# A change to a kernel

A Trainium2 kernel in raw Bass. Each change is traced through the code before it is run; then its result is given, and at the end why.

## The inputs

From the reference program:

~~~python
D_MODEL = 1024
BATCH = 1
SEQ = 256
DEPTH = 2
MLA_HEADS = 8
MLA_NOPE = 64
MLA_ROPE = 32
MLA_V = 64
MLA_Q_RANK = 384
MLA_KV_RANK = 256
DIFF_HEADS = 4
DIFF_HD = 64
DIFF_VD = 2 * DIFF_HD
CONV_CH = 512
CONV_K = 31
D_FF = 2816
FFN_CONV_K = 3
ROPE_THETA = 10000.0
Q_BLOCK = 128
NORM_EPS = 1e-6
N_BRANCH = 3
N_MOD = 6
DIFF_Q_COLS = DIFF_HEADS * 2 * DIFF_HD
DIFF_V_COLS = DIFF_HEADS * DIFF_VD
CONV_COLS = 2 * CONV_CH
GATE_COLS = N_BRANCH * D_MODEL
IN_SIZES = (MLA_Q_RANK, MLA_KV_RANK, MLA_ROPE, DIFF_Q_COLS, DIFF_Q_COLS, DIFF_V_COLS, CONV_COLS, GATE_COLS)
IN_COLS = sum(IN_SIZES)
kernel_name = 'hybrid_mla_diffattn_conformer_convffn_adaln'
~~~

The reference program's inputs, by name, type and shape:

~~~text
x: float32 [1, 256, 1024]
c: float32 [1, 1024]
positions: int32 [1, 256]
ada_w: float32 [2, 1024, 6144]
ada_b: float32 [2, 6144]
norm1_g: float32 [2, 1024]
w_in: float32 [2, 1024, 6304]
q_norm_g: float32 [2, 384]
w_uq: float32 [2, 384, 768]
kv_norm_g: float32 [2, 256]
w_ukv: float32 [2, 256, 1024]
w_out_mla: float32 [2, 512, 1024]
diff_lambda: float32 [2, 4, 64]
diff_subln_g: float32 [2, 128]
w_out_diff: float32 [2, 512, 1024]
conv_dw_w: float32 [2, 31, 512]
conv_dw_b: float32 [2, 512]
conv_ln_g: float32 [2, 512]
conv_ln_b: float32 [2, 512]
w_out_conv: float32 [2, 512, 1024]
w_o: float32 [2, 1024, 1024]
norm2_g: float32 [2, 1024]
w_up: float32 [2, 1024, 5632]
ffn_conv_w: float32 [2, 3, 5632]
ffn_conv_b: float32 [2, 5632]
w_down: float32 [2, 2816, 1024]
final_g: float32 [1024]
~~~

## The kernel

This version passes the check below. Parts that the changes do not touch are left out, as marked.

~~~python
import math
from contextlib import ExitStack
import concourse.bass as bass
import numpy as np
from concourse import mybir
F32 = mybir.dt.float32
F32R = mybir.dt.float32r
BF16 = mybir.dt.bfloat16
I32 = mybir.dt.int32
ALU = mybir.AluOpType
ACT = mybir.ActivationFunctionType
AX = mybir.AxisListType
P = 128
LAYERS, D, T = 2, 1024, 256
DT = D // P
HEADS_M, NOPE, ROPE, QR, KVR = 8, 64, 32, 384, 256
QT, KVT = QR // P, KVR // P
HEADS_D, HD = 4, 64
CONV_CH, TAPS = 512, 31
CT = CONV_CH // P
FF, FTAPS = 2816, 3
FT = FF // P
EPS = 1e-6
SCALE_M = 1.0 / math.sqrt(NOPE + ROPE)
SCALE_D = 1.0 / math.sqrt(HD)
MASKED = -1e30
COL_K_ROPE = QR + KVR
COL_DQ = COL_K_ROPE + 2 * ROPE
COL_DK = COL_DQ + 2 * HEADS_D * HD
COL_DV = COL_DK + 2 * HEADS_D * HD
COL_CONV_A = COL_DV + 2 * HEADS_D * HD
COL_CONV_G = COL_CONV_A + CONV_CH
COL_GATE = COL_CONV_G + CONV_CH
LAT = 0
DIFF = LAT + 3
MLA = DIFF + 5 * 2
OUTS = MLA + 5 * 4
WO = OUTS + 6
UP = WO + 4
DOWN = UP + 2 * FF // 256
CHUNKS = DOWN + FT // 2
RAW = 4
SLOT = 2048
UP_LOOPS = 4
assert CHUNKS % RAW == 0 and LAYERS == 2
GROUPS = 4
PB_DIFF, PB_MLA, PB_OUTS, PB_WO, PB_UP = 4, 12, 32, 44, 48
PB_USES = PB_UP + 22
TR_USES = ["TD0", "TD1", "TD2", "TD3", "TM0A", "TM0B", "TM1A", "TM1B", "TM2A", "TM2B",
           "TM3A", "TM3B"]
OB_USES = ["V0", "PD0", "V1", "PD1", "PD2", "PD3", "PM0", "PM1", "PM2", "PM3"]
ST_USES = ["N1", "LAT", "SUB0", "SPREAD0", "SUB1", "SPREAD1", "LNS", "LNQ", "N2"]
SC_USES = ["D0", "D1", "D2", "D3", "M0", "M1", "M2", "M3"]
ROPED = ["Rq0", "Rk0", "Rq1", "Rk1", "RM0", "RM1", "RM2", "RM3"]
SCORES_AT = {6: "D0", 8: "D1", 11: "D2", 13: "D3", 16: "M0", 21: "M1", 26: "M2", 31: "M3"}
TRANSPOSE_AT = {8: "TD0", 10: "TD1", 13: "TD2", 15: "TD3", 18: "TM0A", 19: "TM0B", 23: "TM1A", 24: "TM1B",
                28: "TM2A", 29: "TM2B", 33: "TM3A", 34: "TM3B"}
VALUES_AT = {9: "PD0", 11: "PD1", 14: "PD2", 16: "PD3", 21: "PM0", 26: "PM1", 31: "PM2", 35: "PM3"}
ROTATE_AT = {4: ["Rq0"], 5: ["Rk0"], 7: ["Rkr"], 9: ["Rq1"], 10: ["Rk1"], 15: ["RM0"], 20: ["RM1"], 25: ["RM2"],
             30: ["RM3"]}
STATS_AT = {3: "LAT", 17: "SUB0", 19: "SPREAD0", 22: "SUB1", 24: "SPREAD1", 27: "LNS", 29: "LNQ"}
TAPS_AT = {8 + i: (0, 1 + 30 * i // 9, 1 + 30 * (i + 1) // 9) for i in range(9)}
TAPS_AT.update({17 + i: (1, 1 + 3 * i, 4 + 3 * i) for i in range(10)})
ADA_PART = 4
ADA_PARTS = [2, 3, 4, 5]
ADA_ONCE, ADA_GAP, ADA_CHUNKS = 8, 12, 16
ADA_STEPS = [1, 4, 7, 10, 14, 18, 22, 25] + [None] * 8
ADA_LOADS = [n + 1 for n in ADA_STEPS[:ADA_ONCE]] + [None] * 4 + [39, 40, 42, 41]
ADA_BUF = [0] * ADA_GAP + [1, 2, 3, 0] * 2
ADA_EVICT_AT = {12: 0, 29: 1, UP + 4 * UP_LOOPS: 3}
ADA_REDUCE_AT = {12: 0, 29: 1, 39: 2, UP + 4 * UP_LOOPS + 1: 3}
assert len(ADA_STEPS) == ADA_CHUNKS and UP + 4 * UP_LOOPS == 59
LATE_Q = 2
LATE_LOADS, LATE_STEPS = [28, 30, 34, 36], [28, 29, 29, 29, 33, 33, 35, 35]
SUM_PARTS = [0, 1, 3]
SUM_STEPS = [66, 67, 67, 68, 69, 70, 70, 71, 72, 73, 73, 73]
SUM_LOADS = [59, 60, 61, 62, 70, 71, 71, 72, 73, 74, 74, 75]
SUM_BUF = [1, 2, 3, 0] * 3
SUM_REDUCE_AT = {69: 0, 72: 1, 74: 2}
def ada_loads(l, a):
    late = 4 * (a >= ADA_CHUNKS)
    if ADA_BUF[a]:
        return l * 5 + 1 + late
    return a + 1 if a < ADA_ONCE else l * 5 + 9 + late
def sum_loads(b):
    return (1 if SUM_BUF[b] else 9) + b // 4 + 1
def ada_order(l, q):
    return {0: l * 7 + 1, 1: 2, 2: l * 6 + 3, 3: l * 6 + 4}[q]
def ada_evicts(l, q):
    return {0: l * 3 + 1, 1: 2, 3: l * 2 + 3}[q]
def ada_done(l, q):
    return {0: l * 12 + 4, 1: 8, 3: l * 8 + 12}[q]
V_N1, V_N2, V_ADAB, V_QG, V_KVG, V_CB, V_LNG, V_LNB, V_SUB, V_FB = 0, 8, 16, 64, 67, 69, 73, 77, 81, 82
ROWS_A = V_FB + 2 * FT
V_CW = ROWS_A
ROWS_B = TAPS * CT
V_FW = V_CW + ROWS_B
V_LAM = V_FW + FTAPS * 2 * FT
NV = V_LAM + 2
C_ID, C_INV, C_LAM = 0, 128, 130
C_MASK = C_LAM + 2 * LAYERS
NC_CONST = C_MASK + 384
TWO_PI_1, TWO_PI_2 = 6.28125, 0.0019350051879882812
TWO_PI_3 = 2 * math.pi - TWO_PI_1 - TWO_PI_2
ROUND = 1.5 * 2.0**23
def constants():
# ... lines 107 to 112 left out
    c[:, C_INV] = np.tile(np.concatenate([-inv(HD), inv(HD)]), 2)
    turn = np.concatenate([-inv(ROPE), inv(ROPE)])
    c[NOPE:NOPE + 2 * ROPE, C_INV + 1] = np.tile(turn, 2)
# ... lines 116 to 120 left out
V_LINKS_UP = 14
FREE = 1
VEC_LOADS, VEC_FIRST = 13, 3
def chunk_size(n):
    if n == LAT + 2:
        return DT * (P + 2 * ROPE)
    if MLA <= n < OUTS and (n - MLA) % 5 == 0:
        return QT * 256
    if MLA <= n < OUTS and (n - MLA) % 5 == 2:
        return KVT * 256
    return SLOT
def gate_of(n):
    p, r = divmod(n - MLA, 5)
    return 3 * p + (1, 3, 4).index(r) if MLA <= n < OUTS and r in (1, 3, 4) else None
# ... lines 135 to 149 left out
    def __init__(self, eng, sem):
        self.eng, self.sem, self.n, self.base = eng, sem, 0, 0
    def link(self, ins, behind=0):
        ins.then_inc(self.sem, 1)
        self.n += 1
        self.eng.wait_ge(self.sem, self.base + self.n - behind)
def trunk_kernel(nc, x, c, positions, ada_w, ada_b, norm1_g, w_in, q_norm_g, w_uq, kv_norm_g, w_ukv, w_out_mla,
# ... lines 157 to 159 left out
    with stack:
        def sb(name, shape, dt=F32, where=stack):
            return where.enter_context(nc.sbuf_tensor(name, shape, dt))
        def bank(name):
            return stack.enter_context(nc.psum_tensor(name, [P, 512], F32))
        def sem(name):
            return stack.enter_context(nc.semaphore(name))
# ... lines 167 to 183 left out
        ones = sb("ones", [P, P])
# ... lines 185 to 187 left out
        vec_all = sb("vec_all", [P, LAYERS, NV])
# ... lines 189 to 191 left out
        mod = sb("mod", [P, 6 * DT])
# ... lines 193 to 218 left out
        G = sb("G", [P, 24, T], F32, mix)
# ... lines 220 to 237 left out
        W = sb("W", [P, 2, 384], F32, heads)
# ... lines 239 to 252 left out
        E = flat_xn[:, 0:768].rearrange("p (m s) -> p m s", m=2)
        vD = [flat_xn[:, 768 + i * 512:768 + (i + 1) * 512].rearrange("p (k t) -> p k t", k=2) for i in range(2)]
        PT = [PT0, flat_xn[:, 1024:1024 + 384]]
# ... lines 256 to 267 left out
        sums = [ups[:, i:i + 2, :, :].rearrange("p a k t -> p (a k t)") for i in (0, 2)]
# ... lines 269 to 273 left out
        PB = [bank("PB0"), bank("PB1")]
        SC = [bank("SC0"), bank("SC1")]
        TR = bank("TR")
        OB = bank("OB")
        ST = bank("ST")
        MI = bank("MI")
        DN = [SC[0], SC[1], TR, OB]
        OUT = [PB, SC]
# ... lines 282 to 288 left out
        st_full, st_read = sem("st_full"), sem("st_read")
        mi_full, mi_read = sem("mi_full"), sem("mi_read")
# ... lines 291 to 293 left out
        ada_sum = sem("ada_summed")
# ... lines 295 to 328 left out
        def load_vectors(eng, some, done):
            for at, q, v in some:
                eng.dma_start(rows[at:at + v.shape[0], q:8:4, :], v).then_inc(done, 16)
        block = stack.enter_context(nc.Block())
        @block.sync
        def _(sp):
# ... lines 335 to 345 left out
            def load(l, n, r=0):
# ... lines 347 to 351 left out
                else:
# ... lines 353 to 355 left out
                    else:
                        sp.wait_ge(ob_full, l * len(OB_USES) + count)
                if n < LAT + 2:
                    src = in_v[l, :, :, n * 256:(n + 1) * 256]
# ... lines 360 to 384 left out
                k, w = src.shape[-2], src.shape[-1]
                sp.dma_start(raw[s][:, 0:k * w].rearrange("p (k c) -> p k c", k=k), src).then_inc(raw_in[s], 16)
            def load_ada(l, a):
                part, i = ADA_PARTS[a // ADA_PART % len(ADA_PARTS)], a % ADA_PART
# ... lines 389 to 392 left out
                elif a:
                    sp.wait_ge(ada_sum, 2 * (a - ADA_CHUNKS + 9))
                if a < ADA_CHUNKS:
                    src = ada_v[:, bass.ds(l * DT + 2 * i, 2), 1024 * part:1024 * (part + 1)]
# ... lines 397 to 399 left out
                b = ADA_BUF[a]
                sp.dma_start(ada[b][:, :, :], src).then_inc(ada_in[b], 16)
            sp.dma_start(xn[:, :, :].rearrange("p (a k) t -> p a (k t)", a=2),
                         x[0, :, :].rearrange("(a p) d -> p a d", p=P)).then_inc(s_x, 16)
# ... lines 404 to 415 left out
            def load_sum(b):
                part, i = SUM_PARTS[b // ADA_PART], b % ADA_PART
                if b < ADA_PART:
                    sp.wait_ge(ada_used, ADA_ONCE + b + 1)
                else:
                    sp.wait_ge(ada_sum, 2 * (b - 3))
                at = SUM_BUF[b]
                sp.dma_start(ada[at][:, :, :],
                             ada_v[:, (LAYERS - 1) * DT + 2 * i:(LAYERS - 1) * DT + 2 * i + 2,
                                   1024 * part:1024 * (part + 1)]).then_inc(ada_in[at], 16)
            def load_late(l, i):
                part = ADA_PARTS[LATE_Q]
                if i == 1 and l == 0:
                    sp.wait_ge(ada_used, ADA_ONCE)
                sp.dma_start(late_ws[i][:, :, :],
                             ada_v[:, l * DT + 2 * i:l * DT + 2 * i + 2, 1024 * part:1024 * (part + 1)]).then_inc(late_in[i], 16)
# ... lines 432 to 449 left out
            def swap_halves(l, i, which):
                if l or i:
                    sp.wait_ge(sc_full, l * len(SC_USES) + 2 * i)
                u = PB_DIFF + 4 * i + (which == "k")
                sp.wait_ge(pb_read[u % 2], FREE + l * (PB_USES // 2) + u // 2 + 1)
                src, dst = {"q": (qraw, qD), "k": (kraw, kD)}[which]
                half = HD // 2
                for at in range(0, P, HD):
                    for to, of in ((at, at + half), (at + half, at)):
                        sp.dma_start(dst[to:to + half, :, :], src[of:of + half, :, :]).then_inc(halves_in[which], 16)
# ... lines 460 to 505 left out
        def _(act):
# ... lines 507 to 512 left out
            def evict_first(l):
                act.activation(vec_all[:, l, 0:V_QG], SC[0][:, l * V_QG:(l + 1) * V_QG], ACT.Copy).then_inc(s_vt, 1)
            def evict_rest(l):
                act.wait_ge(s_vtr_rest, l + 1)
                for at, count, b in ((V_QG, ROWS_A - V_QG, V_QG), (V_CW, ROWS_B, P), (V_FW, 4 * FT, 2 * P),
                                     (V_FW + 4 * FT, 2 * FT, 3 * P)):
                    ins = act.activation(vec_all[:, l, at:at + count], SC[l][:, b:b + count], ACT.Copy)
                ins.then_inc(s_vt_rest, 1)
            def ada_evict(count):
                act.wait_ge(ada_used, count)
                act.activation(ada_rows[:, :], MI[:, :], ACT.Copy).then_inc(ada_out, 1)
            def ada_evict_at(l, n):
                q = ADA_EVICT_AT.get(n)
                if q is None:
                    return
                if q == 1:
                    if l < LAYERS - 1:
                        ada_evict(ada_done(l, q))
                else:
                    ada_evict(ada_done(l, q))
            def squares(l, which):
                for k in range(DT):
                    if which == 0:
                        act.wait_ge(x_ready, l * DT + k + 1)
                    elif k % 2 == 0:
                        u = PB_WO + k // 2
                        act.wait_ge(pb_read[u % 2], FREE + l * (PB_USES // 2) + u // 2 + 1)
                    act.activation(buf[:, k, :], xT[:, k, :], ACT.Square).then_inc(sq_ready, 1)
            def tables():
                act.wait_ge(s_ang, 1)
                act.wait_ge(s_ones, 1)
                act.activation(turns[:, :, :], ang[:, :, :], ACT.Abs).then_inc(s_abs, 1)
                act.activation(sin[:, 0, :], ang[:, 0, :], ACT.Sin)
                act.activation(turnM[96:128, :], ang[96:128, 1, :], ACT.Sin)
                act.wait_ge(s_abs, 1)
                act.activation(cos[:, 0, :], turns[:, 0, :], ACT.Sin, bias=half_pi[:, :], scale=-1.0)
                act.activation(turnM[0:96, :], turns[0:96, 1, :], ACT.Sin, bias=half_pi[0:96, :],
                               scale=-1.0).then_inc(s_table, 1)
            def high(l, n, r=0):
                s, size = n % RAW, chunk_size(n)
                act.wait_ge(raw_in[s], (l * (CHUNKS // RAW) + n // RAW + 1 + r) * 16)
                act.activation(wH[s][:, 0:size], raw[s][:, 0:size], ACT.Copy).then_inc(w_hi, 1)
            def full(l, u, r=0):
                act.wait_ge(pb_full, l * PB_USES + u + 1 + 4 * r)
                return PB[u % 2]
            def st_done(l, use):
                act.wait_ge(st_full, l * len(ST_USES) + ST_USES.index(use) + 1)
            def root(l, which):
                act.wait_ge(st_full, l * len(ST_USES) + ST_USES.index(("N1", "N2")[which]) + 1)
                act.activation(rdev[:, 0:T], ST[:, 0:T], ACT.Sqrt, bias=eps[:, :], scale=1.0 / D).then_inc(st_read, 1)
                if l + which:
                    tanh_again(l, which)
            def tanh_again(l, which):
                act.wait_ge(touched, FREE + 2 * l + which)
                act.activation(touch[:, :], eps[:, :], ACT.Tanh).then_inc(touched, 1)
            def shifted(l, which, some=range(DT)):
                for k in some:
                    act.wait_ge(xn_ready, l * 2 * DT + which * DT + k + 1)
                    shift = mod[:, 3 * which * DT + k:3 * which * DT + k + 1]
                    act.activation(hH[:, k, :], xn[:, k, :], ACT.Identity, bias=shift).then_inc(h_hi, 1)
            def exps(l, use):
                act.wait_ge(nb_ready, l * len(SC_USES) + SC_USES.index(use) + 1)
                for m in range(2):
                    for b, (lo, hi) in enumerate(((0, 128), (128, 384))):
                        i = 2 * m + b
                        ins = act.activation(E[:, m, lo:hi], SC[m][:, lo:hi], ACT.Exp, bias=nmax[:, i:i + 1],
                                             accum_out=esum[:, i:i + 1])
                ins.then_inc(e_ready, 1)
# ... lines 581 to 681 left out
            def up_step(l, n, r=0):
                i, b = divmod(n - UP, 2)
                ada_evict_at(l, n)
                if b == 1:
                    high(l, n + 2, r)
                    act.wait_ge(pb_read[0], FREE + l * (PB_USES // 2) + (PB_UP + n - UP) // 2 + 1 + 2 * r)
                    act.activation(th[:, :, :].rearrange("p k t -> p (k t)"), ca[:, :, :].rearrange("p k t -> p (k t)"),
                                   ACT.Tanh, scale=0.5).then_inc(th_ready, 1)
                pb = full(l, PB_UP + n - UP, r)
                dst = (ca, cb)[b]
                act.wait_ge(gy_ready, FREE + l * (FT // 2) + i + 2 * r)
                for t in range(2):
                    col = b * FT + 2 * i + t
# ... lines 695 to 700 left out
                if b == 1:
                    act.wait_ge(gy_ready, FREE + l * (FT // 2) + i + 1 + 2 * r)
                    act.activation(gH[:, bass.ds(2 * i + 4 * r, 2), :].rearrange("p k t -> p (k t)"),
                                   gy[:, :, :].rearrange("p k t -> p (k t)"), ACT.Copy).then_inc(g_hi, 1)
            def group_evict(g):
                act.wait_ge(pre_used, g + 1)
                act.activation(ada_rows[:, :], MI[:, :], ACT.Copy).then_inc(pre_out, 1)
            squares(0, 0)
            act.wait_ge(s_vtr, 1 + LAYERS)
# ... lines 710 to 755 left out
            act.wait_ge(fin_sums, 1)
            act.activation(rdev[:, 0:4], ST[:, 0:4], ACT.Sqrt, bias=eps[:, :], scale=1.0 / D).then_inc(fin_root, 1)
            act.wait_ge(fin_rms, 1)
            for a in range(2):
# ... lines 760 to 763 left out
        def _(dve):
# ... lines 765 to 774 left out
            dve.tensor_copy(c_act[:, 0, :], MI[:, 0:DT])
            dve.tensor_copy(fin_g[:, :], MI[:, DT:2 * DT]).then_inc(s_vt, 1)
            dve.wait_ge(s_cth, 1)
            dve.wait_ge(s_vt, 1)
# ... lines 779 to 783 left out
            def ada_end(part, order, source, apart=1):
                dve.wait_ge(mi_full, order)
                dve.tensor_tensor(mod[:, part * DT:(part + 1) * DT], MI[:, 0:apart * DT:apart],
                                  source[:, V_ADAB + part * DT:V_ADAB + (part + 1) * DT], ALU.add).then_inc(mi_read, 1)
            dve.wait_ge(s_cst, 16)
            for l in range(LAYERS):
                dve.tensor_copy(vec_all[:, l, V_LAM:V_LAM + 2], cst[:, C_LAM + 2 * l:C_LAM + 2 * l + 2])
            def lam_sums():
                dve.wait_ge(s_lam, 16)
                for m in range(LAYERS):
                    ins = dve.tensor_tensor(lam_p[:, m, :, :], lam_in[:, m, 0::2, :], lam_in[:, m, 1::2, :], ALU.mult)
                link(ins)
                dve.tensor_reduce(lam_s[:, :, :], lam_p[:, :, :, :], AX.X, ALU.add).then_inc(s_lame, 1)
            def lam_end():
                dve.wait_ge(s_lamx, 1)
                link(dve.tensor_tensor(lamb[:, 0, :], lam_s[:, :, 1], lam_s[:, :, 0], ALU.subtract))
                link(dve.tensor_tensor(lamb[:, 1, :], lamb[:, 0, :], vec_all[:, :, V_LAM], ALU.subtract))
                link(dve.tensor_copy(lam_now[:, :], lamb[:, 1, 0:1]))
            def low(l, n, r=0):
                s, size = n % RAW, chunk_size(n)
                dve.wait_ge(w_hi, l * CHUNKS + n + 1 + 4 * r)
                dve.tensor_tensor(wL[s][:, 0:size], raw[s][:, 0:size], wH[s][:, 0:size].bitcast(F32),
                                  ALU.subtract).then_inc(w_lo[s], 1)
            def flat(t):
                return t.rearrange("p k t -> p (k t)")
            def group_norm(g):
                parts = lambda t: t.rearrange("p (a k) -> p a k", a=2)
                dve.wait_ge(pre_full, g + 1)
                dve.tensor_tensor(parts(mod[:, 0:2 * DT])[:, :, 2 * g:2 * g + 2], parts(OB[:, 8 * g:8 * g + 8:2]),
                                  parts(vec_all[:, 0, V_ADAB:V_ADAB + 2 * DT])[:, :, 2 * g:2 * g + 2],
                                  ALU.add).then_inc(pre_read, 1)
                dve.wait_ge(pre_read, g + 1)
                dve.scalar_tensor_tensor(gs[:, 0, 2 * g:2 * g + 2], mod[:, DT + 2 * g:DT + 2 * g + 2], 1.0,
                                         vec_all[:, 0, V_N1 + 2 * g:V_N1 + 2 * g + 2], ALU.add, ALU.mult).then_inc(scale_ready, 1)
                dve.wait_ge(scale_ready, g + 1)
                for k in (2 * g, 2 * g + 1):
                    dve.scalar_tensor_tensor(xn[:, k, :], xT[:, k, :], gs[:, 0, k:k + 1], rdev[:, 0:T], ALU.mult,
                                             ALU.mult).then_inc(xn_ready, 1)
            def group_low(g):
                for k in (2 * g, 2 * g + 1):
                    dve.wait_ge(h_hi, k + 1)
                    dve.scalar_tensor_tensor(hL[:, k, :], xn[:, k, :], mod[:, k:k + 1], hH[:, k, :].bitcast(F32), ALU.add,
                                             ALU.subtract).then_inc(h_lo, 1)
            def norm(l, which):
                dve.wait_ge(st_read, FREE + l * len(ST_USES) + (1, 9)[which])
                link(dve.reciprocal(rdev[:, 0:T], rdev[:, 0:T]))
                for k in range(DT + 2):
                    if k < DT:
                        dve.scalar_tensor_tensor(xn[:, k, :], xT[:, k, :], gs[:, which, k:k + 1], rdev[:, 0:T], ALU.mult,
                                                 ALU.mult).then_inc(xn_ready, 1)
                    if k >= 2:
                        j = k - 2
                        dve.wait_ge(h_hi, l * 2 * DT + which * DT + j + 1)
                        dve.scalar_tensor_tensor(hL[:, j, :], xn[:, j, :], mod[:, 3 * which * DT + j:3 * which * DT + j + 1],
                                                 hH[:, j, :].bitcast(F32), ALU.add, ALU.subtract).then_inc(h_lo, 1)
            def rope(l, use):
                i = int(use[2]) if use[1] != "k" or use[2] != "r" else 0
# ... lines 841 to 844 left out
                else:
                    src, u = (qraw, kraw)[use[1] == "k"], PB_DIFF + 4 * i + (use[1] == "k")
                dve.wait_ge(pb_read[u % 2], FREE + l * (PB_USES // 2) + u // 2 + 1)
                if use == "Rkr":
                    dve.tensor_tensor(kM[64:96, 0, :], krope[64:96, :], turnM[64:96, :], ALU.mult)
# ... lines 850 to 863 left out
                link(dve.tensor_tensor(dst[:, :, :], dst[:, :, :], s, ALU.mult))
                dve.tensor_tensor(dst[:, :, :], dst[:, :, :], rot_s[:, :, :], ALU.add).then_inc(roped, 1)
                dve.wait_ge(roped, l * 8 + ROPED.index(use) + 1)
            def row_max(l, use):
                dve.wait_ge(sc_full, l * len(SC_USES) + SC_USES.index(use) + 1)
                for m in range(2):
                    for b, (lo, hi) in enumerate(((0, 128), (128, 384))):
                        i = 2 * m + b
                        ins = dve.tensor_reduce(nmax[:, i:i + 1], SC[m][:, lo:hi], AX.X, ALU.max, negate=True)
                ins.then_inc(nb_ready, 1)
            def weights(l, use):
                dve.wait_ge(e_ready, FREE + l * len(SC_USES) + SC_USES.index(use) + 1)
                before = {"D0": None, "M0": "TD3"}.get(use, f"TD{int(use[1]) - 1}" if use[0] == "D" else f"TM{int(use[1]) - 1}B")
                if before:
                    dve.wait_ge(tr_full, l * len(TR_USES) + TR_USES.index(before) + 1)
                link(dve.reciprocal(rsum[:, :], esum[:, :]))
                if use[0] == "D":
# ... lines 881 to 892 left out
            def taps(pair, k0, k1):
                for k in range(TAPS - 1 - k0, TAPS - 1 - k1, -1):
                    for t in (2 * pair, 2 * pair + 1):
                        ins = dve.scalar_tensor_tensor(cv[:, t, :], up_pad[:, t, k:k + T],
                                                       vec[:, V_CW + k * CT + t:V_CW + k * CT + t + 1], cv[:, t, :],
                                                       ALU.mult, ALU.add)
                        if (pair, k, t) == (1, 0, CT - 1):
                            ins.then_inc(conv_done, 1)
                        else:
                            link(ins, behind=1)
            def latent_low(l, p):
                dve.wait_ge(o_hi, l * 4 + p + 1)
                dve.tensor_tensor(oAL[:, p, :], OB[:, 0:T], oAH[:, p, :].bitcast(F32), ALU.subtract).then_inc(ob_read, 1)
            def merged_low(l, n):
                for i in range(2 * (n - WO + 2), 2 * (n - WO + 2) + 2):
                    dve.wait_ge(m_hi, l * 4 + i + 1)
                    dve.scalar_tensor_tensor(flat(hL[:, 2 * i:2 * i + 2, :]), flat(buf[:, 2 * i:2 * i + 2, :]), 0.5,
                                             flat(hH[:, 2 * i:2 * i + 2, :]).bitcast(F32), ALU.mult,
                                             ALU.subtract).then_inc(m_lo, 1)
            def mixer_step(l, n):
# ... lines 913 to 926 left out
                if n in (DIFF + 4, DIFF + 9):
                    i = (n - DIFF) // 5
                    u = PB_DIFF + 4 * i + 3
                    dve.wait_ge(pb_read[0], FREE + l * (PB_USES // 2) + (u - 1) // 2 + 1)
                    dve.wait_ge(pb_full, l * PB_USES + u + 1)
                    dve.scalar_tensor_tensor(up_pad[:, 2 * i:2 * i + 2, TAPS - 1:], cth[:, :, :], 1.0,
                                             PB[1][:, :].rearrange("p (k t) -> p k t", k=2), ALU.add,
                                             ALU.mult).then_inc(pb_read[1], 1)
                    dve.wait_ge(pb_read[1], FREE + l * (PB_USES // 2) + u // 2 + 1)
                    for t in (2 * i, 2 * i + 1):
                        ins = dve.tensor_scalar(cv[:, t, :], up_pad[:, t, TAPS - 1:],
# ... lines 938 to 946 left out
                if n == 4:
                    dve.wait_ge(st_read, FREE + l * len(ST_USES) + 2)
                    link(dve.reciprocal(rdev[:, :], rdev[:, :]))
                    for k in range(QT + KVT):
# ... lines 951 to 960 left out
                if n in (18, 23):
                    i = (18, 23).index(n)
                    dve.wait_ge(st_read, FREE + l * len(ST_USES) + 3 + 2 * i)
                    link(dve.reciprocal(rtok[:, :], rtok[:, :]))
                    dve.tensor_tensor(rdev[:, :].rearrange("p (j t) -> p j t", j=4),
                                      ident.unsqueeze(1).broadcast_to([P, 4, P]),
                                      rtok[:, 0:8:2].unsqueeze(2).broadcast_to([P, 4, P]), ALU.mult).then_inc(sub_diag, 1)
                if n in (20, 25):
                    i = (20, 25).index(n)
                    dve.wait_ge(st_full, l * len(ST_USES) + 4 + 2 * i)
                    dve.scalar_tensor_tensor(flat(oBq[:, 2 * i:2 * i + 2, :]), flat(oB[:, 2 * i:2 * i + 2, :]), sub_g[:, :],
                                             ST[:, :], ALU.mult, ALU.mult).then_inc(st_read, 1)
                if n in (22, 27):
                    i = (22, 27).index(n)
# ... lines 975 to 979 left out
                if n == 27:
                    dve.wait_ge(st_full, l * len(ST_USES) + 7)
                    dve.tensor_scalar(rdev[:, 0:T], ST[:, 0:T], -1.0 / CONV_CH, None, ALU.mult).then_inc(st_read, 1)
                    dve.wait_ge(st_read, FREE + l * len(ST_USES) + 7)
                    dve.wait_ge(conv_done, l + 1)
                    for k in range(0, CT, 2):
# ... lines 986 to 988 left out
                if n == 30:
                    dve.wait_ge(st_read, FREE + l * len(ST_USES) + 8)
                    link(dve.reciprocal(rdev[:, 0:T], rdev[:, 0:T]))
                    for t in range(CT):
# ... lines 993 to 1005 left out
                if n >= OUTS:
                    b, half = divmod(n - OUTS, 2)
                    for u in range(2):
# ... lines 1009 to 1014 left out
                        to = dst if b == 0 else flat(xn[:, 2 * i:2 * i + 2, :])
                        dve.scalar_tensor_tensor(to, g, 1.0, PB[use % 2][:, :], ALU.add, ALU.mult).then_inc(pb_read[use % 2], 1)
                        if b:
                            dve.wait_ge(pb_read[use % 2], FREE + l * (PB_USES // 2) + use // 2 + 1)
                            ins = dve.tensor_tensor(dst, dst, to, ALU.add)
                            if b == 2:
# ... lines 1021 to 1045 left out
                            to = late_sum
                        ins = dve.scalar_tensor_tensor(to, w, c, old, ALU.mult, ALU.add)
                    ins.then_inc(late_added, 1)
            def ada_work(l, n):
                late_steps(l, n)
                for at, q in ADA_REDUCE_AT.items():
                    if at + 1 == n and q == 1:
                        if l < LAYERS - 1:
                            ada_end(ADA_PARTS[q], ada_order(l, q), vec)
                    elif at + 1 == n:
                        ada_end(ADA_PARTS[q], ada_order(l, q), vec, 2 if q == LATE_Q else 1)
                        if q == 2:
                            dve.wait_ge(mi_read, ada_order(l, q))
                            link(dve.scalar_tensor_tensor(gs[:, 1, :], mod[:, 4 * DT:5 * DT], 1.0, vec[:, V_N2:V_N2 + DT],
                                                          ALU.add, ALU.mult))
            def ada_sums(l, n):
                steps = [b for b in range(len(SUM_STEPS)) if SUM_STEPS[b] == n]
                ends = [j for at, j in SUM_REDUCE_AT.items() if at + 1 == n]
                if not steps + ends:
                    return
                if l < LAYERS - 1:
                    for j in ends:
                        dve.wait_ge(mi_full, 5 + j)
                        dve.tensor_tensor(mod[:, SUM_PARTS[j] * DT:(SUM_PARTS[j] + 1) * DT], MI[:, 0:2 * DT:2],
                                          vec_all[:, LAYERS - 1, V_ADAB + SUM_PARTS[j] * DT:V_ADAB + (SUM_PARTS[j] + 1) * DT],
                                          ALU.add).then_inc(mi_read, 1)
                    for b in steps:
                        part, i = divmod(b, ADA_PART)
                        acc = sums[part % 2]
                        dve.wait_ge(ada_in[SUM_BUF[b]], 16 * sum_loads(b))
                        for k in range(2):
                            w, c = ada[SUM_BUF[b]][:, k, :], c_col[:, 2 * i + k, 0:1]
                            if i + k == 0:
                                if part == 2:
                                    dve.wait_ge(mi_full, 5)
                                ins = dve.tensor_scalar(acc, w, c, None, ALU.mult)
                            else:
                                dve.wait_ge(ada_sum, 2 * b + k)
                                ins = dve.scalar_tensor_tensor(acc, w, c, acc, ALU.mult, ALU.add)
                            ins.then_inc(ada_sum, 1)
            def up_step(l, n, r=0):
# ... lines 1087 to 1102 left out
                ins.then_inc(pb_read[u % 2], 1)
                dve.wait_ge(pb_read[u % 2], FREE + l * (PB_USES // 2) + u // 2 + 1 + 2 * r)
                if b == 1:
                    dve.scalar_tensor_tensor(flat(gy[:, :, :]), flat(gy[:, :, :]), 0.5, flat(cb[:, :, :]), ALU.mult,
# ... lines 1107 to 1113 left out
            def add_down(l, k):
                if k == 0:
                    dve.wait_ge(mi_read, l * 6 + 4)
                if k == DT - 2:
                    dve.wait_ge(down_used, RAW + (l + 1) * (FT // 2))
                elif k % 2 == 0:
                    dve.wait_ge(down_done, l * 3 + k // 2 + 1)
                dve.scalar_tensor_tensor(xT[:, k, :], DN[k // 2][:, (k % 2) * T:(k % 2 + 1) * T],
                                         mod[:, 5 * DT + k:5 * DT + k + 1], xT[:, k, :], ALU.mult,
                                         ALU.add).then_inc(x_ready, 1)
            def flush_vectors(l):
                if l == 0:
                    dve.wait_ge(s_vt_rest, LAYERS)
                link(dve.tensor_copy(vec[:, :], vec_all[:, l, :]))
                dve.tensor_scalar_mul(vec[:, V_CW:V_CW + ROWS_B], vec[:, V_CW:V_CW + ROWS_B], 0.5)
                dve.tensor_scalar_mul(half_b[:, :], vec[:, V_LNB:V_LNB + CT], 0.5)
                link(dve.tensor_scalar(sub_g[:, :], vec[:, V_SUB:V_SUB + 1], vec[:, V_LAM + 1:V_LAM + 2], None, ALU.mult))
                if l == 0:
                    return
                dve.tensor_copy(lam_now[:, :], lamb[:, 1, l:l + 1])
                dve.wait_ge(mi_read, l * 7)
                link(dve.scalar_tensor_tensor(gs[:, 0, :], mod[:, DT:2 * DT], 1.0, vec[:, V_N1:V_N1 + DT], ALU.add, ALU.mult))
            dve.wait_ge(st_read, FREE + 1)
            dve.reciprocal(rdev[:, 0:T], rdev[:, 0:T]).then_inc(rms_ready, 1)
            dve.wait_ge(s_vt, 1 + LAYERS)
            dve.wait_ge(rms_ready, 1)
            group_norm(0)
            low(0, 0)
            group_low(0)
            group_norm(1)
            group_low(1)
            low(0, 1)
            group_norm(2)
            group_low(2)
            group_norm(3)
            group_low(3)
            for l in range(LAYERS):
                if l:
                    flush_vectors(l)
                    norm(l, 0)
                for n in range(WO):
                    mixer_step(l, n)
                for n in range(WO, UP):
                    low(l, n + 2)
                    ada_work(l, n)
                    u = PB_WO + n - WO
                    dve.wait_ge(pb_full, l * PB_USES + u + 1)
                    for t in range(2):
                        k = 2 * (n - WO) + t
                        ins = dve.scalar_tensor_tensor(xT[:, k, :], PB[u % 2][:, t * T:(t + 1) * T],
                                                       mod[:, 2 * DT + k:2 * DT + k + 1], xT[:, k, :], ALU.mult, ALU.add)
                    ins.then_inc(pb_read[u % 2], 1)
                norm(l, 1)
                ahead = chain.n
                chain.n = 0
                with dve.Fori(0, UP_LOOPS) as r:
# ... lines 1170 to 1202 left out
        def _(pe):
            def after(s, count):
                pe.wait_ge(s, count)
            after(s_cst, 16)
            after(s_cvec, 32)
            pe.transpose(MI[:, 0:2 * DT], rows[0:2 * DT, 8, :], ident[0:2 * DT, 0:2 * DT]).then_inc(s_vtr, 1)
            after(s_x, 16)
            x_rows = xn[:, :, :].rearrange("p (a k) t -> p a (k t)", a=2)
# ... lines 1211 to 1221 left out
            def turn_rest(l):
                after(s_vec_rest, 16 * (VEC_LOADS - VEC_FIRST))
                for q, count in enumerate((ROWS_A, ROWS_B, 4 * FT, 2 * FT)):
                    ins = pe.transpose(SC[l][:, q * P:q * P + count], rows[0:count, 4 * l + q, :], ident[0:count, 0:count])
                ins.then_inc(s_vtr_rest, 1)
            after(s_ones, 1)
            after(s_vt, 1)
            def ada_products(src, i):
                for k in range(2):
                    for half in range(2):
                        q = 2 * k + half
                        ins = pe.matmul(MI[32 * q:32 * q + 32, :], c_col[:, 2 * i + k, :],
                                        src[:, k, half * 512:(half + 1) * 512], start=(i == 0), stop=(i == ADA_PART - 1),
                                        tile_position=(0, 32 * q), skip_group_check=True)
                ins.then_inc(ada_used, 1)
            def reduce_sums(j):
                after(mi_read, 4 + j)
                after(ada_sum, 2 * ADA_PART * (j + 1))
                for m in range(DT):
                    ins = pe.matmul(MI[:, 2 * m:2 * m + 2], sums[j % 2][:, m * P:(m + 1) * P], ones[:, 0:2], start=True,
                                    stop=True, skip_group_check=True)
                ins.then_inc(mi_full, 1)
            def reduce_late(l):
                after(mi_read, l * 6 + LATE_Q)
                after(late_added, 8 * (l + 1))
                for m in range(DT):
                    ins = pe.matmul(MI[:, 2 * m:2 * m + 2], late_sum[:, m * P:(m + 1) * P], ones[:, 0:2], start=True, stop=True,
                                    skip_group_check=True)
                ins.then_inc(mi_full, 1)
            def reduce_ada(evicts):
                after(ada_out, evicts)
                for m in range(4):
                    ins = pe.matmul(MI[:, m:DT:4], ada_rows[:, m * P:(m + 1) * P], halves[:, :], start=True, stop=True,
                                    skip_group_check=True)
                ins.then_inc(mi_full, 1)
            def norm_sum(l, which):
                after(st_read, FREE + l * len(ST_USES) + ST_USES.index(("N1", "N2")[which]))
                for k in range(DT):
                    after(sq_ready, l * 2 * DT + which * DT + k + 1)
                    ins = pe.matmul(ST[:, 0:T], ones[:, :], buf[:, k, :], start=(k == 0), stop=(k == DT - 1))
                ins.then_inc(st_full, 1)
            after(s_silu, 1)
            def split_ready(l, n, r=0):
                after(w_lo[n % RAW], l * (CHUNKS // RAW) + n // RAW + 1 + r)
                return wH[n % RAW], wL[n % RAW]
            def pb_free(l, u, r=0):
                after(pb_read[u % 2], FREE + l * (PB_USES // 2) + u // 2 + 2 * r)
                return PB[u % 2]
            def free(l, s, uses, use):
                after(s, FREE + l * len(uses) + uses.index(use))
            def blocks(out, wh, wl, at, m, kt, xh, xl, first=True, last=True):
                for k in range(kt):
                    a, b = at(wh, k), at(wl, k)
                    pe.matmul(out, a, xh(k), start=first and k == 0, stop=False, skip_group_check=True)
                    pe.matmul(out, a, xl(k), start=False, stop=False, skip_group_check=True)
                    ins = pe.matmul(out, b, xh(k), start=False, stop=last and k == kt - 1, skip_group_check=True)
                return ins
            def cols(width, c0, m):
                return lambda w, k: w[:, k * width + c0:k * width + c0 + m]
            def pair(pb, wh, wl, width, c0, kt, xh, xl, ready=None):
                if ready is not None:
                    return abreast(pb, wh, wl, width, c0, kt, xh, xl, ready)
                for t in range(2):
                    ins = blocks(pb[:, t * T:(t + 1) * T], wh, wl, cols(width, c0 + t * P, P), P, kt, xh, xl)
                return ins
            def abreast(pb, wh, wl, width, c0, kt, xh, xl, ready):
                for k in range(kt):
                    after(*ready(k))
                    for t in range(2):
                        out, at = pb[:, t * T:(t + 1) * T], cols(width, c0 + t * P, P)
                        a, b = at(wh, k), at(wl, k)
                        pe.matmul(out, a, xh(k), start=k == 0 and t == 0, stop=False, skip_group_check=True)
                        pe.matmul(out, a, xl(k), start=False, stop=False, skip_group_check=True)
                        ins = pe.matmul(out, b, xh(k), start=False, stop=k == kt - 1, skip_group_check=True)
                return ins
            hh, hl = (lambda k: hH[:, k, :]), (lambda k: hL[:, k, :])
            def statistic(l, use):
# ... lines 1299 to 1312 left out
                elif use in ("SPREAD0", "SPREAD1"):
                    after(sub_diag, l * 2 + int(use[6]) + 1)
                    free(l, st_read, ST_USES, use)
                    pe.matmul(ST[:, :], ones[:, :], rdev[:, :], start=True, stop=True).then_inc(st_full, 1)
                    return
                elif use == "LNS":
# ... lines 1319 to 1328 left out
            def group_products(g, h):
                after(ada_pre_in[2 * g + h], 16)
                for q in range(4):
                    ins = pe.matmul(MI[32 * q:32 * q + 32, :], c_col[:, 4 * h + q, :], ada_pre[:, 2 * g + h, q, :],
                                    start=(h == 0), stop=(h == 1), tile_position=(0, 32 * q), skip_group_check=True)
                if h == 1:
                    ins.then_inc(pre_used, 1)
            def collect(g):
                after(pre_out, g + 1)
                for m in range(4):
                    at = 8 * g + 2 * m
                    ins = pe.matmul(OB[:, at:at + 2], ada_rows[:, m * P:(m + 1) * P], ones[:, 0:2], start=True, stop=True,
                                    skip_group_check=True)
                ins.then_inc(pre_full, 1)
            def first_chunk(n, g):
                wh, wl = split_ready(0, n)
                for k in (2 * g, 2 * g + 1):
                    after(h_lo, k + 1)
                    for t in range(2):
                        out, at = PB[n][:, t * T:(t + 1) * T], cols(256, t * P, P)
                        pe.matmul(out, at(wh, k), hh(k), start=k == 0 and t == 0, stop=False, skip_group_check=True)
                        pe.matmul(out, at(wh, k), hl(k), start=False, stop=False, skip_group_check=True)
                        ins = pe.matmul(out, at(wl, k), hh(k), start=False, stop=k == DT - 1, skip_group_check=True)
                if g == GROUPS - 1:
                    ins.then_inc(pb_full, 1)
            def h_part(l, which):
                return lambda k: (h_lo, l * 2 * DT + which * DT + k + 1)
            def diagonal(s):
                return s.rearrange("p (b c) -> p b c", b=3)[:, 0::2, :]
# ... lines 1358 to 1398 left out
                    else:
                        q, k = ([s[:, m, :] for m in range(2)] for s in (qM, kM))
                    for m in range(2):
                        pe.matmul(SC[m][:, 0:128], q[m][:, 0:P], k[m][:, 0:P], start=True, stop=False, skip_group_check=True)
                    for m in range(2):
                        pe.matmul(SC[m][:, 128:384], q[m][:, P:T], k[m][:, :], start=False, stop=False, skip_group_check=True)
                    for m in range(2):
                        ins = pe.matmul(diagonal(SC[m][:, 0:384]), identb[:, :], diagonal(maskb[:, :]), start=False,
                                        stop=True, skip_group_check=True)
                    ins.then_inc(sc_full, 1)
            def ada_step(l, a):
                b = ADA_BUF[a]
                after(ada_in[b], ada_loads(l, a) * 16)
                if a % ADA_PART == 0:
                    if l or a:
                        after(mi_read, l * 6 + a // ADA_PART if a < ADA_CHUNKS else 7)
                ada_products(ada[b], a % ADA_PART)
            def ada_at(l, n):
                q = ADA_REDUCE_AT.get(n)
                if q == 1:
                    if l < LAYERS - 1:
                        reduce_ada(ada_evicts(l, q))
                elif q == LATE_Q:
                    reduce_late(l)
                elif q is not None:
                    reduce_ada(ada_evicts(l, q))
                if n in SUM_REDUCE_AT:
                    if l < LAYERS - 1:
                        reduce_sums(SUM_REDUCE_AT[n])
                a = ADA_STEPS.index(n) if n in ADA_STEPS else None
                if a is not None:
                    if l < LAYERS - 1:
                        ada_step(l, a)
# ... lines 1432 to 1544 left out
                    ada_at(l, n)
                    if n == UP - 1:
                        norm_sum(l, 1)
                        for a in range(ADA_GAP, ADA_CHUNKS):
                            ada_step(l, a)
                for r in range(UP_LOOPS):
                    for j in range(4):
                        chunk(l, UP + j, r)
                for n in range(UP + 4 * UP_LOOPS, CHUNKS):
                    chunk(l, n)
                    ada_at(l, n)
                if l < LAYERS - 1:
                    norm_sum(l + 1, 0)
                    for a in range(ADA_CHUNKS, ADA_CHUNKS + ADA_PART):
                        ada_step(l, a)
            def turned(k):
                after(fin_y, k + 1)
                for a in range(2):
                    ins = pe.transpose(OUT[a][k // 4][:, (k % 4) * P:(k % 4 + 1) * P], fin[:, k, a * P:(a + 1) * P], ident)
                    if k % 4 == 3:
                        ins.then_inc(out_turned, 1)
            def squares_turned(k, first=False, last=False):
                for a in range(2):
                    ins = pe.matmul(ST[:, 2 * a:2 * a + 2], buf[:, k, a * P:(a + 1) * P], ones[:, 0:2],
                                    start=first and a == 0, stop=last, skip_group_check=True)
                return ins
            for k in range(DT - 2):
                turned(k)
            after(fin_sum, 1)
            squares_turned(0, first=True)
            for k in range(DT - 2, DT):
# ... lines 1576 to 1580 left out
_INS = ["x", "c", "positions", "ada_w", "ada_b", "norm1_g", "w_in", "q_norm_g", "w_uq", "kv_norm_g", "w_ukv", "w_out_mla",
        "diff_lambda", "diff_subln_g", "w_out_diff", "conv_dw_w", "conv_dw_b", "conv_ln_g", "conv_ln_b", "w_out_conv",
        "w_o", "norm2_g", "w_up", "ffn_conv_w", "ffn_conv_b", "w_down", "final_g"]
def kernel(**inputs):
# ... lines 1585 to 1588 left out
    for name in _INS + ["consts"]:
# ... lines 1590 to 1603 left out
        args.append(nc.dram_tensor(f"in_{name}", a.shape, mybir.dt.from_np(a.dtype), kind="ExternalInput").ap())
    out = nc.dram_tensor("out_0", (1, T, D), F32, kind="ExternalOutput").ap()
# ... lines 1606 to 1609 left out
~~~

## The check

Each version is built for the chip and then run in the instruction-level simulator with its race detector on. The run must end, and the outputs must be finite and agree with the reference within bounds. A version can fail by a data race, a semaphore race, a deadlock, NaN or inf, wrong values, a read of memory that it has not written, or a refusal by the build. The simulator fills memory that was never written with NaN and refuses most reads of bytes that still belong to an earlier tile.

## Change 1, to the kernel above

~~~diff
--- before.py
+++ after.py
@@ -76,7 +76,8 @@
 SUM_STEPS = [66, 67, 67, 68, 69, 70, 70, 71, 72, 73, 73, 73]
 SUM_LOADS = [59, 60, 61, 62, 70, 71, 71, 72, 73, 74, 74, 75]
 SUM_BUF = [1, 2, 3, 0] * 3
-SUM_REDUCE_AT = {69: 0, 72: 1, 74: 2}
+SUM_REDUCE_AT = {69: 0, 72: 1}
+SUM_LAST = 2
 def ada_loads(l, a):
     late = 4 * (a >= ADA_CHUNKS)
     if ADA_BUF[a]:
@@ -1058,6 +1059,12 @@
                             dve.wait_ge(mi_read, ada_order(l, q))
                             link(dve.scalar_tensor_tensor(gs[:, 1, :], mod[:, 4 * DT:5 * DT], 1.0, vec[:, V_N2:V_N2 + DT],
                                                           ALU.add, ALU.mult))
+            def sum_end(j):
+                src = ST[:, T:T + 2 * DT:2] if j == SUM_LAST else MI[:, 0:2 * DT:2]
+                dve.wait_ge(mi_full, 5 + j)
+                dve.tensor_tensor(mod[:, SUM_PARTS[j] * DT:(SUM_PARTS[j] + 1) * DT], src,
+                                  vec_all[:, LAYERS - 1, V_ADAB + SUM_PARTS[j] * DT:V_ADAB + (SUM_PARTS[j] + 1) * DT],
+                                  ALU.add).then_inc(mi_read, 1)
             def ada_sums(l, n):
                 steps = [b for b in range(len(SUM_STEPS)) if SUM_STEPS[b] == n]
                 ends = [j for at, j in SUM_REDUCE_AT.items() if at + 1 == n]
@@ -1065,10 +1072,7 @@
                     return
                 if l < LAYERS - 1:
                     for j in ends:
-                        dve.wait_ge(mi_full, 5 + j)
-                        dve.tensor_tensor(mod[:, SUM_PARTS[j] * DT:(SUM_PARTS[j] + 1) * DT], MI[:, 0:2 * DT:2],
-                                          vec_all[:, LAYERS - 1, V_ADAB + SUM_PARTS[j] * DT:V_ADAB + (SUM_PARTS[j] + 1) * DT],
-                                          ALU.add).then_inc(mi_read, 1)
+                        sum_end(j)
                     for b in steps:
                         part, i = divmod(b, ADA_PART)
                         acc = sums[part % 2]
@@ -1131,7 +1135,7 @@
                 if l == 0:
                     return
                 dve.tensor_copy(lam_now[:, :], lamb[:, 1, l:l + 1])
-                dve.wait_ge(mi_read, l * 7)
+                dve.wait_ge(mi_read, l * 7 - 1)
                 link(dve.scalar_tensor_tensor(gs[:, 0, :], mod[:, DT:2 * DT], 1.0, vec[:, V_N1:V_N1 + DT], ALU.add, ALU.mult))
             dve.wait_ge(st_read, FREE + 1)
             dve.reciprocal(rdev[:, 0:T], rdev[:, 0:T]).then_inc(rms_ready, 1)
@@ -1151,6 +1155,7 @@
                 if l:
                     flush_vectors(l)
                     norm(l, 0)
+                    sum_end(SUM_LAST)
                 for n in range(WO):
                     mixer_step(l, n)
                 for n in range(WO, UP):
@@ -1235,10 +1240,14 @@
                                         tile_position=(0, 32 * q), skip_group_check=True)
                 ins.then_inc(ada_used, 1)
             def reduce_sums(j):
-                after(mi_read, 4 + j)
+                where, at = (ST, T) if j == SUM_LAST else (MI, 0)
+                if j < SUM_LAST:
+                    after(mi_read, 4 + j)
+                else:
+                    after(st_read, FREE + len(ST_USES) + 1)
                 after(ada_sum, 2 * ADA_PART * (j + 1))
                 for m in range(DT):
-                    ins = pe.matmul(MI[:, 2 * m:2 * m + 2], sums[j % 2][:, m * P:(m + 1) * P], ones[:, 0:2], start=True,
+                    ins = pe.matmul(where[:, at + 2 * m:at + 2 * m + 2], sums[j % 2][:, m * P:(m + 1) * P], ones[:, 0:2], start=True,
                                     stop=True, skip_group_check=True)
                 ins.then_inc(mi_full, 1)
             def reduce_late(l):
@@ -1411,7 +1420,7 @@
                 after(ada_in[b], ada_loads(l, a) * 16)
                 if a % ADA_PART == 0:
                     if l or a:
-                        after(mi_read, l * 6 + a // ADA_PART if a < ADA_CHUNKS else 7)
+                        after(mi_read, l * 6 + a // ADA_PART if a < ADA_CHUNKS else 6)
                 ada_products(ada[b], a % ADA_PART)
             def ada_at(l, n):
                 q = ADA_REDUCE_AT.get(n)
@@ -1557,6 +1566,7 @@
                     norm_sum(l + 1, 0)
                     for a in range(ADA_CHUNKS, ADA_CHUNKS + ADA_PART):
                         ada_step(l, a)
+                    reduce_sums(SUM_LAST)
             def turned(k):
                 after(fin_y, k + 1)
                 for a in range(2):
~~~

### Trace

1. The hunks in order.
 - `SUM_REDUCE_AT` loses `74: 2`, and `SUM_LAST = 2` is new.
 - VectorE gains `sum_end(j)`. It reads `MI[:, 0:16:2]`, or `ST[:, T:T+16:2]` for j = 2, waits `mi_full >= 5 + j`, writes `mod` part `SUM_PARTS[j]` and increments `mi_read`.
 - `ada_sums` calls it instead of the inline code.
 - `flush_vectors` waits `mi_read` 6 instead of 7 (l = 1).
 - `sum_end(SUM_LAST)` follows `norm(l, 0)` when l is 1.
 - `reduce_sums` takes bank ST from column 256 for j = 2 and waits `st_read` instead of `mi_read`.
 - `ada_step` for a = 16 waits `mi_read` 6 instead of 7.
 - TensorE calls `reduce_sums(SUM_LAST)` after the layer 0 ada steps.

2. Timetable constants: DIFF = 3, MLA = 13, OUTS = 33, WO = 39, UP = 43, DOWN = 65, CHUNKS = 76. Sum 2 used to be reduced at n = 74 and read by VectorE at n = 75. No entry remains for either, so `ends` is empty there. The sum steps still end at n = 73, which makes `ada_sum` 24.

3. Order of `mi_full`. Layer 0 gives 1, 2, 3, 4 by `ada_order`, and sums 0 and 1 give 5 and 6. The moved reduction gives 7, still before layer 1's first reduction at n = 12, whose `ada_order(1, 0)` is 8. Late part 2 gives 9 and part 3 gives 10. All increments come from TensorE in program order, so `sum_end(2)` waiting for 7 can be met only by the moved reduction. The numbering is intact.

4. Order of `mi_read`. `sum_end(0)` gives 5, `sum_end(1)` gives 6 at n = 73, and `sum_end(2)` gives 7 before `mixer_step(1, 0)`. Layer 1's `ada_end` calls give 8, 9, 10. `reduce_late(1)` waits for 8, `ada_step(1, 12)` waits 6 + 3 = 9, and `add_down(1, 0)` waits 10. Each finds the same event as before.

5. Is 6 enough in `flush_vectors`? It reads `mod[:, DT:2 * DT]`, part 1. `SUM_PARTS[1]` is 1, written by `sum_end(1)`, which raises `mi_read` to 6. Part 0, read by ScalarE's `shifted(1, 0)`, came with 5. Part 3 is the one still missing, and its readers are `shifted(1, 1)` and the second norm. VectorE produces the gate for those, `xn_ready` 25 and up, in `norm(1, 1)`, long after `sum_end(2)`. Intermediate waits such as `mi_read` 9 in `ada_work` also cover the VectorE write. The smaller value is sufficient.

6. Is 6 enough for `ada_step(0, 16)`, which starts a new group in MI? The last contents of MI are sum 1's columns, read by `sum_end(1)` with `mi_read` 6. Sum 2 no longer touches MI. The group in MI has to stay intact until ScalarE evicts it at `ada_used` 16 in layer 1, and VectorE's moved read is of ST, not MI. Its start flags cannot clear MI's bits. That also closes the bank-collision question on MI.

7. Bank ST before the moved write. `norm_sum(1, 0)` writes `ST[:, 0:T]` and raises `st_full` to 10. ScalarE's `root(1, 0)` reads it and raises `st_read`. The value before was FREE + 9 = 10, the wait that `norm_sum(1, 0)` itself uses. After `root` it is 11. `reduce_sums(2)` waits FREE + 9 + 1 = 11, so ScalarE's read is complete. PSUM page of the Trainium skill: two engines in one bank and quadrant at once collide even on disjoint columns, and a starting matmul clears bits over the whole 2 KiB bank. The wait keeps the engines apart, and the norm sum is already finished and read, so cleared bits harm nothing. Each of the 8 matmuls is a complete one-shot group on its own two columns.

8. Columns: 256 + 2·7 + 2 = 272, inside 512. VectorE reads 8 columns of stride 2 from 256, matching 8 columns of `mod` and 8 of `vec_all`. There is one PSUM tensor input, 4-byte reads, and an SBUF output. All are legal.

9. ST after the write. The next user is LAT in layer 1 at n = 3, with a free value of 11, already met. VectorE's reciprocal over all of `rdev` suggests LAT fills columns 256 and up. Could it overwrite the sums before `sum_end(2)` reads? Chunk 2 of layer 1 needs `w_lo` from `low(1, 2)`. By the n + 2 pattern, chunks 0 and 1 are lowered ahead and chunk 2 in the mixer steps, which follow `sum_end(2)` in VectorE's strict FIFO. TensorE cannot finish chunks 2 and 3 and reach LAT without that increment. The exact statistic and mixer lines are left out, but the printed `for n in range(WO)` loop places every mixer step after the read. Ordered.

10. Deadlock: VectorE in `norm(1, 0)` waits `st_read` 11 and `h_hi`, given by ScalarE after `root` and `shifted`. From TensorE these need only `norm_sum(1, 0)`, which it has issued. TensorE then needs `ada_in` for a = 16..19, whose loads wait `ada_sum` 18, 20, 22, 24, all reached by n = 73. Then come `st_read` 11 and `ada_sum` 24, both available, and `mi_full` 7 releases VectorE. One new edge: VectorE no longer runs `low(1, 2)` before those ada steps. A queued load of raw chunk (1, 6) ahead of the ada loads on the sync queue would need it. The order of that queue is in left-out lines. Load (1, 4) presumably depends on earlier slots, and `SUM_LOADS` ends at 75, pointing to ada loads near the layer boundary. No cycle is visible.

11. Lifetime of the source. `sums[0]` is `ups[:, 0:2]`, now read by TensorE later. Newly concurrent writers are, among others, VectorE's `flush_vectors` and `norm` (`vec`, `half_b`, `sub_g`, `lam_now`, `gs`, `rdev`, `xn`, `hL`) and ScalarE's `squares` and `shifted` (`buf`, `hH`). Do any share bytes with `ups`? `hH` and `hL` are live during the up phase beside the conv scratch, so they are separate from it. The allocations of `ups`, `xn` and `buf` are left out. No printed line aliases them. Mixer writes by VectorE come after `mi_full` 7. Those by ScalarE that follow a chunk come after TensorE's later matmuls, which complete in order. Inputs to the reduction are complete at `ada_sum` 24.

12. Could `sums[0]` be stale or half replaced? Part 2 restarts it only after `mi_full` 5, and nothing sums after b = 11. In layer 1 the reduction and `ada_sums` are both suppressed by `l < LAYERS - 1`, and `sum_end` runs once under `if l`. Increments and waits stay balanced.

13. Weighing: the printed lines close every count, bank and flag. The riskiest new access is VectorE's read of `ST[:, T:T + 2 * DT:2]`, closed by `dve.wait_ge(mi_full, 5 + j)` on one side and by `sum_end(SUM_LAST)` preceding the mixer steps on the other. What remains is the unseen placement of `ups`, where a race would arise if it shares bytes with `xn`, and the sync queue order. The forecast is a pass.

Verdict before the run: it passes the check (chance of passing: 79 in 100).

### Result

The version passed the check. It also gave the right result on a Trainium2 chip.

## Why change 1 passed

A near version failed with a data race:

~~~text
PsumBankConflict: PSUM bank conflict (core 0): PE WRITE(ST) and the earlier Activation READ(ST) both use PSUM bank 6, partitions 0-31, and nothing orders them: the earlier instruction is Activation instruction #340 and engine PE is only synchronized with Activation instructions through #339.
Prior Instruction I-1241 : ACT Activation wait:S[st_full]>=10 out=[dt.float32@rdev_set:[[512, 128], [1, 256]]] in=[dt.float32@ST_set:[[512, 128], [1, 256]], dt.float32@eps_set:[[1, 128], [1, 1]], 0.0009765625, 0] func=ActivationFunctionType.Sqrt  update:S[st_read]++1
[cut]
~~~

From that version to this one:

~~~diff
--- before.py
+++ after.py
@@ -1244,4 +1244,6 @@
                 if j < SUM_LAST:
                     after(mi_read, 4 + j)
+                else:
+                    after(st_read, FREE + len(ST_USES) + 1)
                 after(ada_sum, 2 * ADA_PART * (j + 1))
                 for m in range(DT):
~~~

The risky part is the new write by `reduce_sums(SUM_LAST)` into ST. `norm_sum(1, 0)` has just filled `ST[:, 0:T]`, and ScalarE's `root(1, 0)` reads it. The sums land at columns 256 to 271: other bytes, but the same bank and the same partitions. The line that keeps this right is `after(st_read, FREE + len(ST_USES) + 1)`, that is 1 + 9 + 1 = 11. `norm_sum(1, 0)` itself starts at 10, and the increment from `root(1, 0)` makes 11.

The near version lacks the `else:` and this wait. Its remaining waits, `ada_in`, `mi_read` 6 in `ada_step(0, 16)` and `ada_sum` 24, do not cover `root`. The message names that pair: a PE write of ST against the Activation Sqrt that waits `st_full` >= 10 and increments `st_read`. This is instruction #340, with PE synchronized only through #339.

The deciding rule, one bank and quadrant for one engine at a time, stands in the message and in the Trainium skill's PSUM page. That page adds that disjoint columns still collide. The near version on a chip: not run.

VectorE's read of the sums waits `mi_full` 7. The next ST use, LAT, is likely held back through `low` in the mixer steps, whose lines are left out.

The trace in hindsight. Step 7 decided it: it derived `st_read` 11 and named both the bank collision and the cleared bits.

Step 11 is false where "Newly concurrent writers are" includes "ScalarE's `squares`". `norm_sum(1, 0)` waits `sq_ready` up to 16 + 0 + 8 = 24 before TensorE reaches the reduction, so those eight squares are finished by then.

Step 9 rested on the left-out mixer and statistic lines. Step 10 guessed at the sync queue order, and step 11 at where `ups` lies. The result settles these for the build and the simulator's race detector: no cycle, and no unordered overlap was reported. The chip run also gave the right result.

To carry over. When a TensorE result moves into unused columns of a PSUM bank that holds another result, check that the write waits, directly or through other engines' waits, for the other engine's last read of that bank; here that meant counting the semaphore one past the value that allowed the earlier write.
